# A change to a kernel

A Trainium2 kernel in raw Bass. Each change is traced through the code before it is run; then its result is given, and at the end why.

## The inputs

From the reference program:

~~~python
D_MODEL = 2048
BATCH = 1
SEQ = 512
DEPTH = 1
CTX_LEN = 256
GRID_W = 64
S5_WIDTH = 1024
S5_GROUP = 16
S5_GROUPS = S5_WIDTH // S5_GROUP
S5_STATE = 64
HY_WIDTH = 1024
HY_BANDS = 16
HY_POS_DIM = 1 + 2 * HY_BANDS
HY_HIDDEN = 64
HY_DECAY_TARGET = 1e-2
HY_FAST_PCT = 0.3
HY_SLOW_PCT = 1.5
SHORT_CONV = 3
D_FF = -(-8 * D_MODEL // (3 * 256)) * 256
IN_COLS = S5_WIDTH + 3 * HY_WIDTH + 2 * D_MODEL
N_ADA = 6
EPS = 1e-6
DT_MIN = 1e-3
DT_MAX = 1e-1
kernel_name = "hybrid_s5_hyena_prefix_dit_block"
~~~

The reference program's inputs, by name, type and shape:

~~~text
x: float32 [1, 512, 2048]
c: float32 [1, 2048]
ctx: float32 [1, 256, 2048]
c_ctx: float32 [2048]
w_ada: float32 [1, 2048, 12288]
b_ada: float32 [1, 12288]
norm_mix: float32 [1, 2048]
w_in: float32 [1, 2048, 8192]
s5_a_re: float32 [1, 2, 64, 64]
s5_a_im: float32 [1, 2, 64, 64]
s5_log_dt: float32 [1, 2, 64]
s5_b_re: float32 [1, 2, 64, 64, 16]
s5_b_im: float32 [1, 2, 64, 64, 16]
s5_c_re: float32 [1, 2, 64, 16, 64]
s5_c_im: float32 [1, 2, 64, 16, 64]
s5_d: float32 [1, 1024]
w_glu: float32 [1, 1024, 4096]
hy_conv_w: float32 [1, 3, 3072]
hy_conv_b: float32 [1, 3072]
hy_f1_w: float32 [1, 33, 64]
hy_f1_b: float32 [1, 64]
hy_f1_freq: float32 [1, 64]
hy_f2_w: float32 [1, 64, 64]
hy_f2_b: float32 [1, 64]
hy_f2_freq: float32 [1, 64]
hy_f3_w: float32 [1, 64, 2048]
hy_decay: float32 [1, 2, 1024]
hy_bias: float32 [1, 1024]
w_hy_out: float32 [1, 1024, 2048]
w_out: float32 [1, 2048, 2048]
norm_ffn: float32 [1, 2048]
w_ffn_in: float32 [1, 2048, 11264]
w_ffn_out: float32 [1, 5632, 2048]
norm_f: float32 [2048]
~~~

## The kernel

This version passes the check below. Parts that the changes do not touch are left out, as marked.

~~~python
import math
import numpy as np
import concourse.bass as bass
from concourse import mybir
P = 128
D = 2048
SEQ = 512
CTX = 256
GRID = 64
S5W = 1024
HYW = 1024
STATE = 64
# ... lines 13 to 19 left out
ST = S5W // P
NPAIR = S5W // 32
NDQ = 2 * NPAIR
NG = S5W // GROUP
NDG = 2 * NG
NS = NG // 4
# ... lines 26 to 30 left out
QTILES = DFF // P // 4
# ... lines 32 to 35 left out
N_IN = 2 * 64
N_MRG = 3 * KT
N_OUT = 2 * KT
H_MRG = N_IN
H_OUT = H_MRG + N_MRG
N_HU = H_OUT + N_OUT
U_K = 4
U_H = 8
U_G = 32
SCAN_H = 18
# ... lines 46 to 51 stand in the diff
PLACE = [ORDER.index(m) for m in range(KT)]
F_IN = 4 * QTILES
F_Q = F_IN + 2 * KT
F_CUT = 6 * P
N_FFN = N_HU + 4 * F_Q
# ... lines 57 to 62 left out
MUL, ADD, SUB = ALU.mult, ALU.add, ALU.subtract
# ... lines 64 to 70 left out
        self.eng, self.sem, self.base, self.k = eng, sem, 0, 0
# ... lines 72 to 79 left out
def block_kernel(nc, vecs_d, w_ac_d, w_ar_d, w_in_d, w_glu_d, w_hy_d, w_out_d, w_fi_d, w_fo_d, x_d, ctx_d,
# ... lines 81 to 84 left out
    def at(name, off_kb, shape, dt=F32):
        return nc.alloc_sbuf_tensor_at(name, shape, dt, offset=base + int(off_kb * kb))
# ... lines 87 to 92 left out
    silu_c = at("silu_c", o, [P, KT, 2]); o += 32 * 4 / kb
# ... lines 94 to 149 left out
    TL = [at(f"toeplitz{j}", 202.25 + 2 * j, [P, 4, P]) for j in range(2)]
# ... lines 151 to 153 left out
    uT_hi = at("uT_hi", 24, [P, 4, CW], F32R)
    uT_lo = at("uT_lo", 28, [P, 4, CW], F32R)
    tf_hi = at("tf_hi", 158, [P, 2, 4, CW], F32R)
    tf_lo = at("tf_lo", 166, [P, 2, 4, CW], F32R)
    tf_raw = at("tf_raw", 166, [P, 2, 4, CW])
    tg_hi = at("tg_hi", 62, [P, 2, 2, 2, CW], F32R)
    tg_lo = at("tg_lo", 70, [P, 2, 2, 2, CW], F32R)
    tg_raw = at("tg_raw", 70, [P, 2, 2, 2, CW])
    spec = at("spectrum", 78, [P, 2, 2, CW])
    odd = [at(f"odd_part{j}", 82 + 2 * j, [P, 2, CW]) for j in range(2)]
    yf = [at(f"y_fold{j}", 86 + 4 * j, [P, 2, 2, CW]) for j in range(2)]
    Y_hi = at("Y_hi", 94, [P, 2, 2, 2, CW], F32R)
    Y_lo = at("Y_lo", 102, [P, 2, 2, 2, CW], F32R)
    part = at("glu_part", 110, [P, N_FILL, SEQ])
    kfr = [at(f"kf_in{j}", 40 + 4 * j, [P, 2, 2, CW]) for j in range(2)]
    ca, cb = at("by_a", 32, [P, 2, 2, CW]), at("by_b", 36, [P, 2, 2, CW])
    cy = [at(f"cy{j}", pow_at + 2 * j, [P, SEQ]) for j in range(2)]
    sg = at("glu_gate", pow_at + 4, [P, SEQ])
    y_st = [at(f"y_st{c}", 24 + 4 * c, [P, 2, CH, NC_LAT]) for c in range(4)]
    yg_hi = at("yg_hi", 174, [P, ST, SEQ], F32R)
    yg_lo = at("yg_lo", 190, [P, ST, SEQ], F32R)
# ... lines 175 to 181 stand in the diff
    mg_hi = at("mg_hi", 62, [P, KT, SEQ], F32R)
    mg_lo = at("mg_lo", 94, [P, KT, SEQ], F32R)
# ... lines 184 to 194 left out
    ps = [nc.alloc_psum_tensor(f"ps{j}", [P, 512], F32) for j in range(8)]
# ... lines 196 to 198 left out
    def sem(name):
        return nc.alloc_semaphore(name)
# ... lines 201 to 205 left out
    am_in = [sem(f"ada_mix_loaded{j}") for j in range(3)]
    am_used, am_row, am_cmb, ada1_used = (sem(n) for n in
# ... lines 208 to 214 stand in the diff
    s_silu = sem("silu_c_ready")
    acc1_red, acc1_mod = sem("ada1_acc_reduced"), sem("ada1_coef_ready")
# ... lines 217 to 228 left out
    hy_free, uh_rd, x0_rd, uh_out, x0_out = (sem(n) for n in
        ("hy_free", "uh_ready", "x0_ready", "uh_stored", "x0_stored"))
# ... lines 231 to 237 stand in the diff
    rec_dn = sem("scan_done")
    xr_rd, l_ps, ld_rd, l_out, y_ps, y_ev, y_out = (sem(n) for n in
        ("xr_ready", "lags_psum", "lags_ready", "lags_stored", "y_psum", "y_ready", "y_stored"))
    y_in = [sem(f"y_loaded{j}") for j in range(2)]
    gel, ygh, ygl = (sem(n) for n in ("gelu_ready", "yg_hi_ready", "yg_lo_ready"))
    uh_in, x0_in, tf_in, tg_in = ([sem(f"{n}_loaded{j}") for j in range(2)] for n in ("uh", "x0", "tf", "tg"))
    tb_hi, tb_lo = sem("table_hi_ready"), sem("table_lo_ready")
    ut_ps, ut_h, ut_l = sem("uT_psum"), sem("uT_hi_ready"), sem("uT_lo_ready")
    pq_ps, pq_ev, k_in = sem("spec_psum"), sem("spec_free"), [sem(f"kf_in{j}") for j in range(2)]
    yv, yh, yl = sem("Y_ready"), sem("Y_hi_ready"), sem("Y_lo_ready")
    cv_ps, cv_out, od_cp, oh, ol = (sem(n) for n in ("conv_psum", "conv_gated", "odd_copied", "hyo_hi_ready", "hyo_lo_ready"))
    gt_in = [sem(f"gates_loaded{j}") for j in range(2)]
    m_sg, m_free, m_sum, m_hi, m_lo = (sem(n) for n in
# ... lines 251 to 261 left out
    def w_slice(n):
        if n < H_MRG:
            return w_in_d[n // 2][:, HU * (n % 2):HU * (n % 2) + HU]
        if n < H_OUT:
            m, r = PARTS[n - H_MRG]
            return w_hy_d[m] if r == 2 else w_glu_d[m][:, HU * r:HU * r + HU]
        m, r = (n - H_OUT) // 2, n % 2
# ... lines 269 to 275 left out
    def width(n):
        r = (n - N_HU) % F_Q - F_IN
# ... lines 278 to 283 stand in the diff
        def _(sp):
            def x_in(g):
                sp.dma_start(x_raw[:, 4 * g:4 * g + 4, :], x_d[:, 4 * g:4 * g + 4, :]).then_inc(s_x[g], 16)
            def ada_mix(c):
                if c >= 3:
                    sp.wait_ge(am_used, c - 2)
                sp.dma_start(ada[c % 3][:, :, :, :].rearrange("p j s m -> p (j s m)"), w_ac_d[c]).then_inc(am_in[c % 3], 16)
            def tab_in(c):
                sp.dma_start(tab_f[c][:, :, :], tabk_d[c].rearrange("p (t k) -> p t k", t=4)).then_inc(s_tabf[c], 16)
            def weights(n):
                if n >= 3:
                    sp.wait_ge(w_used, n - 2)
                sp.dma_start(hw_raw[slot(n)][:, :], w_slice(n)).then_inc(w_ld[slot(n)], 16)
            sp.dma_start(filt[:, :], filt_d).then_inc(s_filt, 16)
            sp.dma_start(vecs[:, :], vecs_d).then_inc(s_vec, 16)
            ada_mix(0)
            sp.dma_start(hyb[:, :], hyb_d).then_inc(s_dec, 16)
            sp.dma_start(decay[:, :], decay_d.to_broadcast([P, 2 * HYW])).then_inc(s_dec, 16)
            sp.dma_start(f3w[:, :], f3w_d).then_inc(s_f3w, 16)
# ... lines 303 to 309 left out
            sp.dma_start(ident[:, :], ident_d).then_inc(s_id, 16)
# ... lines 311 to 314 left out
            sp.wait_ge(s_squ, 2 * KT)
# ... lines 316 to 321 left out
            def gates_in(i):
                if i >= 2:
                    sp.wait_ge(m_sum, i - 1)
                sp.dma_start(gT[i % 2][:, :, :], gates_v[:, ORDER[i]].rearrange("g p t -> p g t")).then_inc(gt_in[i % 2], 16)
            for j in range(2 * N_FILL):
                weights(H_MRG + j)
            for b in range(2):
                sp.wait_ge(g_st[b], 16 * KT)
            sp.wait_ge(pq_ps, 8)
            for i in range(2):
                gates_in(i)
            n = H_MRG + 2 * N_FILL
# ... lines 334 to 339 left out
            def ffn_weights(f):
                n = N_HU + f
                if f == 0:
                    sp.wait_ge(m_sum, KT)
                else:
                    sp.wait_ge(w_used, n - 3)
# ... lines 346 to 352 stand in the diff
            for g in range(8):
                sp.wait_ge(o_rd, 2 * (g + 1))
                sp.dma_start(out_d[2 * g:2 * g + 2].rearrange("k p t -> p k t"),
                             xacc[:, 2 * g:2 * g + 2, :]).then_inc(s_out, 16)
            sp.wait_ge(s_out, 128)
        @block.gpsimd
        def _(pool):
# ... lines 360 to 371 left out
            def b_slot(t):
                if t >= 2:
                    pool.wait_ge(bl_rd[1], t - 1)
                pool.dma_start(b_st[t % 2][:, :, :, :, :].rearrange("p k d g h -> p (k d g h)"), s5b_d[t]).then_inc(b_in[t % 2], 16)
            def c_slot(t):
# ... lines 377 to 379 left out
                pool.dma_start(c_st[t % 2][:, :, :].rearrange("p k h -> p (k h)"), s5c_d[t]).then_inc(c_in[t % 2], 16)
# ... lines 381 to 389 stand in the diff
                if half:
# ... lines 391 to 396 left out
            for v in range(25):
# ... lines 398 to 403 left out
                if v + 2 < NS:
                    b_slot(v + 2)
            pool.wait_ge(bl_rd[1], NS)
            c_slot(0)
            c_slot(1)
            pool.wait_ge(uh_out, 16 * ST)
            def toeplitz(t):
                pool.wait_ge(ld_rd, t + 1)
                pool.dma_start(l_d[t], Lst[t % 2][:, :]).then_inc(l_out, 16)
                if t + 2 < NS:
                    c_slot(t + 2)
# ... lines 415 to 417 left out
                for g in range(4):
                    lags = bass.AP(tensor=l_d.tensor, offset=(P * t + 32 * g) * 15 * GROUP,
                                   ap=[[GROUP, CH], [15 * GROUP, GROUP], [1, P]])
                    pool.dma_start(TL[t % 2][:, g, :], lags).then_inc(t_in[t % 2], 16)
            def store_y(half):
                pool.wait_ge(y_ev, NS // 2 * (half + 1))
# ... lines 424 to 426 left out
            for t in range(NS):
                toeplitz(t)
                if t == 9:
                    store_y(0)
            pool.wait_ge(y_ps, NS)
            pool.wait_ge(uh_out, 16 * ST)
            pool.wait_ge(x0_out, 16 * ST)
            def filter_spectrum(n):
                q, p = n // 2, n % 2
                if n >= 2:
                    pool.wait_ge(yv, n - 1)
                for e in range(2):
                    pool.dma_start(kfr[p][:, e, :, :], kf_d[2 * e + p, :, :, CW * q:CW * q + CW].rearrange("s p c -> p s c")
# ... lines 440 to 456 left out
                pool.dma_start(tg_raw[:, s, :, :, :].rearrange("p f e t -> p (f e t)"), tabs_d[2 + s]).then_inc(tg_in[s], 16)
# ... lines 458 to 472 stand in the diff
            def split_hi(n):
                act.wait_ge(w_ld[slot(n)], 16 * loads[n])
                act.activation(hw_hi[slot(n)][:, 0:width(n)], hw_raw[slot(n)][:, 0:width(n)], ACT.Copy).then_inc(w_hi, 1)
            act.wait_ge(s_vec, 16)
            act.activation(silu_c[:, :, 0], vecs[:, V_C:V_C + KT], ACT.Silu)
            act.activation(silu_c[:, :, 1], vecs[:, V_CC:V_CC + KT], ACT.Silu).then_inc(s_silu, 1)
# ... lines 479 to 603 left out
            for v in range(24):
# ... lines 605 to 609 left out
                split_hi(2 * u + 2)
                if 1 <= v < 17:
                    input_matrices(v - 1)
                split_hi(2 * u + 3)
            def gate_tile(g):
                b = g % 2
                act.wait_ge(w_used, 2 * (U_G + g) + 2)
                if g >= 2:
                    act.wait_ge(g_st[b], 16 * (g // 2))
                act.activation(gst[b][:, :], ps[b][:, :], ACT.Sigmoid).then_inc(g_free, 1)
                act.wait_ge(g_free, g + 1)
                act.dma_start(gates_d[g], gst[b][:, :]).then_inc(g_st[b], 16)
            def out_states(t):
# ... lines 623 to 626 left out
                for d in range(2):
                    for a in range(2):
                        for ri in range(2):
                            src = X[64 * a:64 * a + 64, NC_CTX - 1:NCH - 1, ri, NPAIR * d + 2 * t:NPAIR * d + 2 * t + 2]
                            dst = XS[t % 2][64 * ri:64 * ri + 64, d, a::2, :]
# ... lines 632 to 639 stand in the diff
                                   ps[2 + e][:, :], ACT.Copy).then_inc(ut_h, 1)
            def gelu(c):
                if c % 2 == 0:
                    act.wait_ge(y_in[c // 2], 32)
                act.activation(yg_f[:, 2 * c:2 * c + 2, :].rearrange("p c (i j) -> p c i j", j=CH),
                               y_st[c][:, :, :, :].rearrange("p c j i -> p c i j"),
                               ACT.Gelu_apprx_tanh).then_inc(gel, 1)
            def gelu_hi(c):
                act.wait_ge(gel, c + 1)
                act.activation(yg_hi[:, 2 * c:2 * c + 2, :], yg_f[:, 2 * c:2 * c + 2, :], ACT.Copy).then_inc(ygh, 1)
# ... lines 650 to 652 left out
            for g in range(32):
                u = U_G + g
# ... lines 655 to 685 stand in the diff
                if n >= 2:
                    act.wait_ge(cv_ps, 2 * (n // 2))
                act.activation(Y_hi[:, n % 2, :, :, :], yf[n % 2][:, :, :, :], ACT.Copy).then_inc(yh, 1)
            def inverse_table(s):
                act.wait_ge(tg_in[s], 16)
                act.activation(tg_hi[:, s, :, :, :], tg_raw[:, s, :, :, :], ACT.Copy).then_inc(tb_hi, 1)
            def conv_hi(i):
                act.wait_ge(cv_out, i + 1)
                act.activation(hyo_hi[:, i, :], cy[i % 2][:, :], ACT.Copy).then_inc(oh, 1)
            def fill_gate(m):
# ... lines 696 to 702 stand in the diff
                odd_copy(2 * q + 1)
                split_hi(n + 2)
# ... lines 705 to 727 stand in the diff
                act.wait_ge(m_sum, i + 1)
                act.activation(mg_hi[:, ORDER[i], :], S1[i % 2][:, :], ACT.Copy).then_inc(m_hi, 1)
            n = H_MRG + 2 * N_FILL
            for i in range(KT):
                split_hi(n + 2)
                if i:
                    merged_hi(i - 1)
                if ORDER[i] >= N_FILL:
                    split_hi(n + 3)
                    act.wait_ge(w_used, n + 2)
                    act.activation(S0[i % 2][:, :], ps[3 * (ORDER[i] % 2) + 1][:, :], ACT.Sigmoid).then_inc(m_sg, 1)
                    split_hi(n + 4)
                n += 3 if ORDER[i] >= N_FILL else 1
            merged_hi(KT - 1)
            for m in range(KT - 1):
                split_hi(H_OUT + 2 * m + 2)
                split_hi(H_OUT + 2 * m + 3)
# ... lines 745 to 748 left out
            for f in range(3):
                split_hi(N_HU + f)
            rms_sqrt(2)
            for k in range(KT):
# ... lines 753 to 755 left out
                if k == 3:
                    split_hi(N_HU + 3)
# ... lines 758 to 788 left out
        def _(dve):
            chain = Chain(dve, dch)
            link, mark = chain.link, chain.mark
            tt, ts, stt = dve.tensor_tensor, dve.tensor_scalar, dve.scalar_tensor_tensor
            def split_lo(n):
                s, w = slot(n), width(n)
                dve.wait_ge(w_hi, n + 1)
                tt(hw_lo[s][:, 0:w], hw_raw[s][:, 0:w], hw_hi[s][:, 0:w].bitcast(F32), SUB).then_inc(w_lo, 1)
# ... lines 797 to 845 left out
            def mix_coefficients(c):
# ... lines 847 to 849 left out
                ts(mu[:, c, :], md[:, c, 2:4], 1.0, vecs[:, V_NM + c:V_NM + c + 1], ADD, MUL).then_inc(c_mod, 1)
                dve.wait_ge(c_mod, c + 1)
            def h_scaled(k):
                stt(x_raw[:, k, :], x_raw[:, k, :], mu[:, k, 0:1], rs_x[:, :], MUL, MUL).then_inc(s_hv, 1)
            def h_lo_tile(k):
                dve.wait_ge(s_hh, k + 1)
                stt(h_lo[:, k, :], x_raw[:, k, :], md[:, k, 0:1], h_hi[:, k, :].bitcast(F32), ADD, SUB).then_inc(s_hl, 1)
            def hc_scaled(k):
                if k == 0:
                    dve.wait_ge(s_squ, KT)
                stt(c_raw[:, k, :], c_raw[:, k, :], mu[:, k, 1:2], rs_c[:, :], MUL, MUL).then_inc(cv_, 1)
            def hc_lo_tile(k):
                dve.wait_ge(ch_, k + 1)
                stt(hc_lo[:, k, :], c_raw[:, k, :], md[:, k, 1:2], hc_hi[:, k, :].bitcast(F32), ADD, SUB).then_inc(cl_, 1)
# ... lines 864 to 868 left out
            def filter_fold(st):
# ... lines 870 to 873 left out
                even, odd = ps[2 * b][:, :], kf_odd[b][:, :]
                link(dve.tensor_copy(odd, ps[2 * b + 1][:, :]))
                tt(kfs[b][:, 0, :], even, odd, ADD)
                tt(kfs[b][:, 1, :], even, odd, SUB).then_inc(kf_free, 1)
# ... lines 878 to 888 left out
            for st in range(8):
# ... lines 890 to 898 left out
                if st == 4:
# ... lines 900 to 905 left out
                    for j in range(6):
                        ts(dg[:, j, :], ident[:, :], rt6[:, 4, j:j + 1], None, MUL).then_inc(s_dg, 1)
# ... lines 908 to 957 left out
            def readout_powers():
# ... lines 959 to 966 left out
                for a in range(2):
                    r = slice(64 * a, 64 * a + 64)
                    for ri in range(2):
                        dve.tensor_copy(lam8[r, 0, ri, :], l8[r, 0, a::2])
                        ts(lam8[r, 1, ri, :], l8[r, 1, a::2], (1.0, -1.0)[ri], None, MUL)
                ts(pq[64:128, 0, :, :], pq[64:128, 0, :, :], -1.0, None, MUL)
                ts(pw[0:64, 1, :, :], pw[0:64, 1, :, :], -1.0, None, MUL).then_inc(s_pow, 1)
# ... lines 974 to 988 stand in the diff
                cols = slice(N_ADA0 + 8 * g, N_ADA0 + 8 * g + 8)
                tt(mod_x[:, cols], bank[:, 400 + 8 * (g % 2):408 + 8 * (g % 2)],
                   vecs[:, V_BADA + cols.start:V_BADA + cols.stop], ADD).then_inc(acc1_mod, 1)
                dve.wait_ge(acc1_mod, g + 1)
            for u in range(U_K, U_H):
                if u == U_K:
                    pole_angles()
                split_lo(2 * u + 2)
# ... lines 997 to 1000 left out
                split_lo(2 * u + 3)
            def short_conv(t):
                c, part = t // 3, t % 3
                dst = (st_a, st_b, st_c)[part]
# ... lines 1005 to 1007 left out
                if c and part == 0:
                    dve.wait_ge(uh_out, 16 * c)
                if c and part == 2:
# ... lines 1011 to 1014 left out
                link(ts(dst[:, :], y[:, :], w[1], vecs[:, V_CB + t:V_CB + t + 1], MUL, ADD))
                link(stt(dst[:, 1:SEQ], y[:, 0:SEQ - 1], w[0], dst[:, 1:SEQ], MUL, ADD))
                stt(dst[:, 0:SEQ - 1], y[:, 1:SEQ], w[2], dst[:, 0:SEQ - 1], MUL, ADD).then_inc(hy_free, 1)
                dve.wait_ge(hy_free, t + 1)
                if part == 1:
                    tt(st_a[:, :], st_a[:, :], st_b[:, :], MUL).then_inc(uh_rd, 1)
                    dve.wait_ge(uh_rd, c + 1)
                if part == 2:
# ... lines 1023 to 1030 left out
            def input_table(t, d):
                if d == 0:
                    dve.wait_ge(b_in[t % 2], 16 * (t // 2 + 1))
# ... lines 1034 to 1045 left out
            for v in range(24):
# ... lines 1047 to 1052 left out
                if v >= SCAN_H:
                    if v == SCAN_H:
                        dve.wait_ge(xs_ev, NS)
# ... lines 1056 to 1058 left out
                if v < NS:
# ... lines 1060 to 1062 left out
            def readout_table(t, d):
                if d == 0:
                    dve.wait_ge(c_in[t % 2], 16 * (t // 2 + 1))
# ... lines 1066 to 1085 left out
            def transposed_u(q):
                for e in range(2):
                    dve.wait_ge(ut_h, 2 * q + e + 1)
                    tile = (slice(None), slice(2 * e, 2 * e + 2), slice(None))
                    tt(uT_lo[tile].rearrange("p t c -> p (t c)"), ps[2 + e][:, :],
                       uT_hi[tile].rearrange("p t c -> p (t c)").bitcast(F32), SUB).then_inc(ut_l, 1)
            def gelu_lo(c):
                dve.wait_ge(ygh, c + 1)
                for k in range(2 * c, 2 * c + 2):
                    tt(yg_lo[:, k, :], yg_f[:, k, :], yg_hi[:, k, :].bitcast(F32), SUB).then_inc(ygl, 1)
# ... lines 1096 to 1101 stand in the diff
                if g < P3:
                    s0 = scanned + 7 * g
# ... lines 1104 to 1106 left out
                if 0 <= g - P3 - 1 < NS:
                    lags(g - P3 - 1)
# ... lines 1109 to 1119 stand in the diff
                        tt(tf_lo[:, s, :, :], tf_raw[:, s, :, :], tf_hi[:, s, :, :].bitcast(F32), SUB).then_inc(tb_lo, 1)
                if g < P3:
# ... lines 1122 to 1126 left out
            def spectrum_products(n):
                q, p = n // 2, n % 2
                even, o = ps[2 + 2 * p][:, :].rearrange("p (s c) -> p s c", s=2), odd[p][:, :, :]
                dve.wait_ge(pq_ps, n + 1)
                dve.wait_ge(od_cp, n + 1)
                if n:
                    dve.wait_ge(yv, n)
                tt(spec[:, 0, :, :], even, o, ADD)
                tt(spec[:, 1, :, :], even, o, SUB).then_inc(pq_ev, 1)
                dve.wait_ge(pq_ev, n + 1)
                dve.wait_ge(k_in[p], 32 * (q + 1))
                kr, ki = (kfr[p][:, :, s, :].unsqueeze(2).to_broadcast([P, 2, 2, CW]) for s in range(2))
# ... lines 1139 to 1145 left out
                tt(yf[p][:, 1, :, :], ca[:, 0, :, :], ca[:, 1, :, :], SUB).then_inc(yv, 1)
            def spectrum_lo(n):
                dve.wait_ge(yh, n + 1)
                tt(Y_lo[:, n % 2, :, :, :], yf[n % 2][:, :, :, :], Y_hi[:, n % 2, :, :, :].bitcast(F32), SUB).then_inc(yl, 1)
            def inverse_table(s):
                dve.wait_ge(tb_hi, 3 + s)
                tt(tg_lo[:, s, :, :, :], tg_raw[:, s, :, :, :], tg_hi[:, s, :, :, :].bitcast(F32), SUB).then_inc(tb_lo, 1)
# ... lines 1153 to 1162 left out
            def conv_lo(i):
                dve.wait_ge(oh, i + 1)
# ... lines 1165 to 1171 stand in the diff
                split_lo(n + 2)
                if q:
                    conv_products(2 * q - 2)
# ... lines 1175 to 1199 stand in the diff
                conv_lo(i)
            def merge(i, n):
                m, a, s = ORDER[i], S0[i % 2], S1[i % 2]
                if m >= N_FILL:
                    b = 3 * (m % 2)
                    dve.wait_ge(m_sg, N_FILL + sum(o >= N_FILL for o in ORDER[:i + 1]))
                    link(tt(s[:, :], ps[b][:, :], a[:, :], MUL))
                    v, hy = s, ps[b + 2]
                else:
                    v, hy = part[:, m, :], ps[7]
# ... lines 1210 to 1212 left out
                tt(a[:, :], hy[:, :], gT[i % 2][:, 1, :], MUL).then_inc(m_free, 1)
                dve.wait_ge(m_free, N_FILL + i + 1)
                tt(s[:, :], s[:, :], a[:, :], ADD).then_inc(m_sum, 1)
            def merged_lo(i):
                dve.wait_ge(m_hi, i + 1)
                tt(mg_lo[:, ORDER[i], :], S1[i % 2][:, :], mg_hi[:, ORDER[i], :].bitcast(F32), SUB).then_inc(m_lo, 1)
# ... lines 1219 to 1239 stand in the diff
            merge(KT - 1, n)
            merged_lo(KT - 1)
# ... lines 1242 to 1245 left out
            def residual(m):
                dve.wait_ge(w_used, H_OUT + 2 * m + 2)
                stt(xacc[:, m, :], ps[6 + m % 2][:, :], mod_x[:, 2 * KT + m:2 * KT + m + 1], xacc[:, m, :],
# ... lines 1249 to 1251 left out
            for m in range(KT):
                n = H_OUT + 2 * m
                if m < KT - 1:
                    split_lo(n + 2)
                if m in (1, 6, 11):
                    ada_mod((2, 3, 4)[m // 5], ps[0])
# ... lines 1258 to 1260 left out
                    dve.wait_ge(s_pos, 32)
                if m % 4 == 0:
# ... lines 1263 to 1272 stand in the diff
            ada_mod(5, ps[0])
            link(stt(mul_f[:, :], mod_x[:, 4 * KT:5 * KT], 1.0, vecs[:, V_NF:V_NF + KT], ADD, MUL))
            split_lo(N_HU + 1)
            residual(KT - 1)
            dve.sem_inc(s_acc, 1)
            def rstd_tokens(v):
                a, b, c, e = (rt[:, j, :] for j in range(4))
                dve.wait_ge(s_ss, v)
                link(ts(a, ps[6][:, 0:4], 1.0 / D, EPS, MUL, ADD))
# ... lines 1282 to 1285 left out
                link(ts(e, e, -0.5, 1.5, MUL, ADD))
                link(tt(rt[:, 4, :], e, c, MUL))
                for j in range(4):
                    ts(ct[3][:, P * j:P * j + P], ident[:, :], rt[:, 4, j:j + 1], None, MUL).then_inc(s_dg, 1)
                dve.wait_ge(s_rsb, v - 1)
            rstd_tokens(2)
            def scaled(k):
                if k >= 2:
                    dve.wait_ge(s_hl, KT + k - 1)
                stt(ct[1 + k % 2][:, :], xacc[:, k, :], mul_f[:, k:k + 1], ps[6][:, :], MUL, MUL).then_inc(s_hm, 1)
            scaled(0)
            for k in range(KT):
# ... lines 1298 to 1300 left out
                stt(h2_lo[:, k, :], ct[1 + k % 2][:, :], mod_x[:, 3 * KT + k:3 * KT + k + 1],
                    h2_hi[:, k, :].bitcast(F32), ADD, SUB).then_inc(s_hl, 1)
                if k == 2:
                    split_lo(N_HU + 2)
                if k == 5:
                    split_lo(N_HU + 3)
# ... lines 1307 to 1314 left out
            def down(q, m):
                dve.wait_ge(w_used, N_HU + F_Q * q + F_IN + 2 * m + 2)
# ... lines 1317 to 1359 left out
            for m in range(KT):
                stt(xacc[:, m, :], xacc[:, m, :], vecs[:, V_NO + m:V_NO + m + 1], ps[6][:, :], MUL, MUL).then_inc(o_rd, 1)
        @block.tensor
        def _(pe):
            mm = pe.matmul
            def product(out, wh, wl, xh, xl, nk, first=True, last=True):
                for k in range(nk):
                    mm(out, wh(k), xh(k), start=first and k == 0, stop=False)
                    mm(out, wh(k), xl(k), start=False, stop=False)
                    ins = mm(out, wl(k), xh(k), start=False, stop=last and k == nk - 1)
                return ins
# ... lines 1371 to 1375 left out
            def sums(k):
                pe.wait_ge(s_sq, k + 1)
                bank, w = (5, CTX) if k < KT else (4, SEQ)
# ... lines 1379 to 1486 left out
            def ada_columns(g, bank):
                pe.wait_ge(ada1_used, 16 * (g + 1))
                for j in range(8):
                    ins = mm(bank[:, 400 + 8 * (g % 2) + j:401 + 8 * (g % 2) + j], accm[g % 2][:, P * j:P * j + P],
                             ones[:, 0:1], start=True, stop=True)
                ins.then_inc(acc1_red, 1)
            def half_unit(n, out, xh, xl, k0, first, last, nk=ST, each=None):
                pe.wait_ge(w_lo, n + 1)
                wh, wl = w_tile(hw_hi[slot(n)]), w_tile(hw_lo[slot(n)])
                for k in range(nk):
                    if each is not None:
                        pe.wait_ge(each[0], (each[1][k0 + k] if each[1] is PLACE else each[1] + k0 + k) + 1)
                    mm(out, wh(k), xh[:, k0 + k, :], start=first and k == 0, stop=False)
                    mm(out, wh(k), xl[:, k0 + k, :], start=False, stop=False)
                    ins = mm(out, wl(k), xh[:, k0 + k, :], start=False, stop=last and k == nk - 1)
                ins.then_inc(w_used, 1)
# ... lines 1503 to 1537 left out
            for v in range(24):
# ... lines 1539 to 1542 left out
                half_unit(2 * u, ps[u % 2][:, :], h_hi, h_lo, 0, True, False)
                if 1 <= v < 17:
                    input_transposes(v - 1)
                half_unit(2 * u + 1, ps[u % 2][:, :], h_hi, h_lo, ST, False, True)
# ... lines 1547 to 1559 left out
            def chunk_outputs(t):
                pe.wait_ge(xr_rd, t + 1)
                pe.wait_ge(t_in[t % 2], 64 * (t // 2 + 1))
# ... lines 1563 to 1569 left out
                    ins = mm(out, TL[t % 2][:, g, :], U8[:, 4 * t + g, NC_CTX:], start=False, stop=True)
# ... lines 1571 to 1579 stand in the diff
                                               uh[:, 2 * q + c, 2 * P * t + e:2 * P * t + 2 * P:2], ident[:, :])
                    ins.then_inc(ut_ps, 1)
# ... lines 1582 to 1594 stand in the diff
                for p in range(2):
# ... lines 1596 to 1603 stand in the diff
                    ins.then_inc(pq_ps, 1)
            def inverse(q):
                pe.wait_ge(yl, 2 * q + 2)
                for c in range(2):
# ... lines 1608 to 1610 left out
                    for e in range(2):
                        for s in range(2):
                            ins = product(ps[6 + c][:, CW * e:CW * e + CW], lambda f: Y_hi[:, f, e, s, P * c:P * c + P],
                                          lambda f: Y_lo[:, f, e, s, P * c:P * c + P], lambda f: tg_hi[:, s, f, e, :],
# ... lines 1615 to 1624 stand in the diff
                if q == 1:
# ... lines 1626 to 1632 left out
            inverse(3)
# ... lines 1634 to 1642 stand in the diff
                    n += 1
                    continue
                pe.wait_ge(m_free, N_FILL + PLACE[m - 2] + 1 if m >= N_FILL + 2 else N_FILL)
                half_unit(n, ps[b][:, :], yg_hi, yg_lo, 0, True, True)
                half_unit(n + 1, ps[b + 1][:, :], yg_hi, yg_lo, 0, True, True)
                if i == 0:
                    pe.wait_ge(ol, 8)
                half_unit(n + 2, ps[b + 2][:, :], hyo_hi, hyo_lo, 0, True, True)
                n += 3
            for m in range(KT):
                n, out = H_OUT + 2 * m, ps[6 + m % 2][:, :]
                if m >= 2:
                    pe.wait_ge(o_free, m - 1)
                if m == 1:
                    ada_columns(2, ps[0])
                if m == 5:
                    pe.wait_ge(acc1_mod, 3)
                    ada_columns(3, ps[0])
                if m == 10:
                    pe.wait_ge(acc1_mod, 4)
                    ada_columns(4, ps[0])
                if m == 15:
                    pe.wait_ge(acc1_mod, 5)
                    ada_columns(5, ps[0])
                each = (m_lo, PLACE) if m == 0 else None
                half_unit(n, out, mg_hi, mg_lo, 0, True, False, each=each)
                half_unit(n + 1, out, mg_hi, mg_lo, ST, False, True, each=each)
# ... lines 1670 to 1680 left out
            for j in range(4):
                pe.wait_ge(w_lo, N_HU + j + 1)
# ... lines 1683 to 1692 left out
            for q in range(4):
# ... lines 1694 to 1708 left out
                for m in range(KT):
# ... lines 1710 to 1712 left out
                    each = (fl_rd, QTILES * q) if m == 0 else None
# ... lines 1714 to 1716 left out
def tables():
# ... lines 1718 to 1720 left out
    rows = (np.arange(SEQ // GRID, dtype=f32)[None, :] * omega[:, None]).astype(f32)
# ... lines 1722 to 1741 left out
    return postab, np.ascontiguousarray(feats.T), negt, tabs, tabk, np.eye(P, dtype=f32)
# ... lines 1743 to 1827 left out
~~~

## The check

Each version is built for the chip and then run in the instruction-level simulator with its race detector on. The run must end, and the outputs must be finite and agree with the reference within bounds. A version can fail by a data race, a semaphore race, a deadlock, NaN or inf, wrong values, a read of memory that it has not written, or a refusal by the build. The simulator fills memory that was never written with NaN and refuses most reads of bytes that still belong to an earlier tile.

## Change 1, to the kernel above

~~~diff
--- before.py
+++ after.py
@@ -46,6 +46,8 @@
 P3 = 10
 CW = 256
 N_FILL = 6
+BANK = (0, 1, 5)
+N_WIDE = 96
 ORDER = [m for j in range(N_FILL) for m in (N_FILL + j, j)] + list(range(2 * N_FILL, KT))
 PARTS = [(m, r) for m in range(N_FILL) for r in range(2)] + [
     (m, r) for m in ORDER for r in (range(3) if m >= N_FILL else (2,))]
@@ -175,7 +177,7 @@
     yg_f = at("yg_f", 190, [P, ST, SEQ])
     hyo_hi = at("hyo_hi", 126, [P, ST, SEQ], F32R)
     hyo_lo = at("hyo_lo", 142, [P, ST, SEQ], F32R)
-    ada1m = [at(f"ada1m_{j}", 24 + 4 * j, [P, 1024]) for j in range(2)]
+    ada1m = [at(f"ada1m_{j}", (24, 28, 40, 44)[j], [P, 1024]) for j in range(4)]
     accm = [at(f"accm{j}", 32 + 4 * j, [P, 1024]) for j in range(2)]
     ct = [at(f"ct{j}", pow_at + 2 * j, [P, 512]) for j in range(4)]
     rt = at("rstd_tok", 61.5, [P, 7, 4])
@@ -208,7 +210,6 @@
         ("ada_mix_used", "ada_rows_ready", "ada_columns_psum", "ada1_used"))
     s_rsp, s_rs, c_mod, cv_, ch_, cl_ = (sem(n) for n in
         ("rstd_psum", "rstd_ready", "mod_coef_ready", "hc_scaled", "hc_hi_ready", "hc_lo_ready"))
-    ada1_in = [sem(f"ada1_loaded{j}") for j in range(2)]
     w_ld = [sem(f"hw_loaded{s}") for s in range(4)]
     w_hi, w_lo, w_used = sem("hw_hi_ready"), sem("hw_lo_ready"), sem("hw_used")
     dch = sem("dve_chain")
@@ -231,7 +232,8 @@
     g_free = sem("gate_free")
     g_st = [sem(f"gate_stored{j}") for j in range(2)]
     s_pow = sem("powers_ready")
-    b_in, c_in, t_in = ([sem(f"{n}_loaded{j}") for j in range(2)] for n in ("b_slot", "c_slot", "toeplitz"))
+    b_in, c_in, t_in = ([sem(f"{n}_loaded{j}") for j in range(2)] for n in ("b_slot_or_ada1_b", "c_slot", "toeplitz"))
+    ada1_in = [sem("ada1_loaded0"), sem("ada1_loaded1"), b_in[0], b_in[1]]
     bl_rd = [sem(f"blam_ready{d}") for d in range(2)]
     cl_rd = [sem(f"clam_ready{d}") for d in range(2)]
     bl_tr, mt_rd, xs_ps, xs_ev = (sem(n) for n in ("blam_transposed", "m_in_ready", "x_psum", "x_stored"))
@@ -278,6 +280,11 @@
         return HU if n < N_HU or r < 0 else (F_CUT, UNIT2 - F_CUT)[r % 2]
     def slot(n):
         return n % 3 if n < N_HU else (3, 1, 2, 0)[(n - N_HU) % 4]
+    def row_slot(r):
+        return r % 4 if r < N_WIDE else r % 2
+    def row_loads(r):
+        s = row_slot(r)
+        return sum(row_slot(i) == s for i in range(r + 1)) + (NS // 2 if s >= 2 else 0)
     loads = [sum(slot(i) == slot(n) for i in range(n + 1)) for n in range(N_FFN)]
     with nc.Block() as block:
         @block.sync
@@ -346,7 +353,8 @@
                 sp.dma_start(hw_raw[slot(n)][:, 0:width(n)], ffn_slice(f)).then_inc(w_ld[slot(n)], 16)
             for n in range(H_OUT, N_HU):
                 weights(n)
-                if n == H_OUT + 4:
+                if n == N_HU - 2:
+                    sp.wait_ge(ada1_used, N_WIDE)
                     ffn_weights(0)
             for f in range(1, 4 * F_Q):
                 ffn_weights(f)
@@ -381,9 +389,9 @@
             b_slot(0)
             b_slot(1)
             def ada_in(r):
-                if r >= 2:
-                    pool.wait_ge(ada1_used, r - 1)
-                pool.dma_start(ada1m[r % 2][:, :], w_ar_d[r]).then_inc(ada1_in[r % 2], 16)
+                if r >= 4:
+                    pool.wait_ge(ada1_used, r - (3 if r < N_WIDE + 2 else 1))
+                pool.dma_start(ada1m[row_slot(r)][:, :], w_ar_d[r]).then_inc(ada1_in[row_slot(r)], 16)
             for half in range(2):
                 for b in range(2):
                     pool.wait_ge(u_out[b], 32 * (half + 1))
@@ -458,15 +466,17 @@
             for n in range(2, 8):
                 filter_spectrum(n)
             pool.wait_ge(pq_ps, 8)
-            for r in range(52):
+            for r in range(62):
+                if 2 <= r < 4:
+                    pool.wait_ge(yv, 5 + r)
                 ada_in(r)
             pool.wait_ge(w_used, H_OUT)
             pool.dma_start(postab2[:, :, :], postab_d).then_inc(s_pos, 16)
             for g in range(4):
                 pool.dma_start(xacc[:, 4 * g:4 * g + 4, :], x_d[:, 4 * g:4 * g + 4, :]).then_inc(xa_in[g], 16)
-                for r in range((52, 60, 72, 84)[g], (60, 72, 84, 96)[g]):
+                for r in range((62, 68, 80, 92)[g], (68, 80, 92, N_WIDE)[g]):
                     ada_in(r)
-            for r in range(96, 128):
+            for r in range(N_WIDE, 128):
                 ada_in(r)
         @block.scalar
         def _(act):
@@ -632,8 +642,7 @@
                             ins = act.activation(dst if d == 0 else dst[:, :, ::-1], src.rearrange("p c q -> p q c"), ACT.Copy)
                 ins.then_inc(xr_rd, 1)
             def transposed_u(q):
-                if q:
-                    act.wait_ge(pq_ps, 2 * q)
+                act.wait_ge(*((pq_ps, 2 * q) if q else (gel, 2)))
                 for e in range(2):
                     act.wait_ge(ut_ps, 2 * q + e + 1)
                     act.activation(uT_hi[:, 2 * e:2 * e + 2, :].rearrange("p t c -> p (t c)"),
@@ -655,31 +664,35 @@
                 if g == 1:
                     act.wait_ge(x0_out, 16 * ST)
                     act.wait_ge(hy_free, 24)
-                if g:
+                if g and g < 31:
                     gate_tile(g - 1)
+                if g == 30:
+                    gelu(0)
+                if g == 31:
+                    gelu(3)
+                    transposed_u(0)
+                    gelu_hi(0)
+                    gelu_hi(1)
                 split_hi(2 * u + 2)
                 if g == 30:
-                    for c in range(4):
-                        gelu(c)
+                    gelu(1)
+                    gelu(2)
                 if g == 31:
-                    for c in range(2, 4):
-                        gelu_hi(c)
-                    transposed_u(0)
+                    gelu_hi(2)
+                    gelu_hi(3)
                 split_hi(2 * u + 3)
                 if g == 29:
                     for s in range(2):
                         forward_table(s)
-                if g == 30:
-                    for c in range(2):
-                        gelu_hi(c)
                 if 0 <= g - P3 < 16:
                     out_states(g - P3)
+            gate_tile(30)
             gate_tile(31)
             def odd_copy(n):
                 act.wait_ge(pq_ps, n + 1)
                 if n >= 2:
                     act.wait_ge(pq_ev, n - 1)
-                act.activation(odd[n % 2][:, :, :].rearrange("p s c -> p (s c)"), ps[3 + 2 * (n % 2)][:, :],
+                act.activation(odd[n % 2][:, :, :].rearrange("p s c -> p (s c)"), ps[3][:, :],
                                ACT.Copy).then_inc(od_cp, 1)
             def spectrum_hi(n):
                 act.wait_ge(yv, n + 1)
@@ -696,7 +709,7 @@
                 act.wait_ge(w_used, H_MRG + 2 * m + 2)
                 if m:
                     act.wait_ge(m_free, m)
-                act.activation(sg[:, :], ps[1][:, :], ACT.Sigmoid).then_inc(m_sg, 1)
+                act.activation(sg[:, :], ps[BANK[(2 * m + 1) % 3]][:, :], ACT.Sigmoid).then_inc(m_sg, 1)
             for q in range(4):
                 n = H_MRG + 3 * q
                 odd_copy(2 * q)
@@ -705,23 +718,20 @@
                 if q < 3:
                     transposed_u(q + 1)
                 spectrum_hi(2 * q)
-                if q == 0:
-                    inverse_table(0)
-                else:
-                    conv_hi(2 * q - 2)
-                split_hi(n + 3)
-                if q:
-                    conv_hi(2 * q - 1)
-                else:
-                    inverse_table(1)
-                spectrum_hi(2 * q + 1)
+                for e in range(2):
+                    if q:
+                        conv_hi(2 * q - 2 + e)
+                    else:
+                        inverse_table(e)
                 if q % 2:
                     fill_gate(3 * q // 2)
-                    split_hi(n + 4)
+                spectrum_hi(2 * q + 1)
+                split_hi(n + 3)
+                if q % 2 == 0:
+                    fill_gate(3 * q // 2)
+                split_hi(n + 4)
+                if q % 2:
                     fill_gate(3 * q // 2 + 1)
-                else:
-                    split_hi(n + 4)
-                    fill_gate(3 * q // 2)
             conv_hi(6)
             conv_hi(7)
             def merged_hi(i):
@@ -974,15 +984,15 @@
                 dve.wait_ge(s_pow, 1)
             def ada_row(r):
                 g, k = r // 16, r % 16
-                dve.wait_ge(ada1_in[r % 2], 16 * (r // 2 + 1))
+                dve.wait_ge(ada1_in[row_slot(r)], 16 * row_loads(r))
                 a = accm[g % 2][:, :]
                 if k == 0:
                     if g >= 2:
                         dve.wait_ge(acc1_red, g - 1)
-                    ins = ts(a, ada1m[r % 2][:, :], silu_c[:, k:k + 1, 0], None, MUL)
+                    ins = ts(a, ada1m[row_slot(r)][:, :], silu_c[:, k:k + 1, 0], None, MUL)
                 else:
                     dve.wait_ge(ada1_used, r)
-                    ins = stt(a, ada1m[r % 2][:, :], silu_c[:, k:k + 1, 0], a, MUL, ADD)
+                    ins = stt(a, ada1m[row_slot(r)][:, :], silu_c[:, k:k + 1, 0], a, MUL, ADD)
                 ins.then_inc(ada1_used, 1)
             def ada_mod(g, bank):
                 dve.wait_ge(acc1_red, g + 1)
@@ -1096,6 +1106,8 @@
             scanned = 1 + 5 * (24 - SCAN_H)
             for g in range(32):
                 u = U_G + g
+                if g == 31:
+                    transposed_u(0)
                 split_lo(2 * u + 2)
                 if g == 0:
                     short_conv(23)
@@ -1109,11 +1121,9 @@
                 if 0 <= g - P3 - 2 < NS:
                     outputs(g - P3 - 2)
                 if g == 31:
-                    transposed_u(0)
-                split_lo(2 * u + 3)
-                if g == 31:
                     for c in range(4):
                         gelu_lo(c)
+                split_lo(2 * u + 3)
                 if g == 29:
                     for s in range(2):
                         dve.wait_ge(tb_hi, s + 1)
@@ -1165,7 +1175,7 @@
                 tt(hyo_lo[:, i, :], cy[i % 2][:, :], hyo_hi[:, i, :].bitcast(F32), SUB).then_inc(ol, 1)
             def fill_product(m):
                 dve.wait_ge(m_sg, m + 1)
-                tt(part[:, m, :], ps[0][:, :], sg[:, :], MUL).then_inc(m_free, 1)
+                tt(part[:, m, :], ps[BANK[2 * m % 3]][:, :], sg[:, :], MUL).then_inc(m_free, 1)
             for q in range(4):
                 n = H_MRG + 3 * q
                 spectrum_products(2 * q)
@@ -1175,25 +1185,22 @@
                     conv_products(2 * q - 1)
                 if q < 3:
                     transposed_u(q + 1)
-                spectrum_lo(2 * q)
                 spectrum_products(2 * q + 1)
-                if q:
-                    conv_lo(2 * q - 2)
-                else:
-                    inverse_table(0)
-                split_lo(n + 3)
-                if q:
-                    conv_lo(2 * q - 1)
-                else:
-                    inverse_table(1)
-                spectrum_lo(2 * q + 1)
                 if q % 2:
                     fill_product(3 * q // 2)
-                    split_lo(n + 4)
+                spectrum_lo(2 * q)
+                for e in range(2):
+                    if q:
+                        conv_lo(2 * q - 2 + e)
+                    else:
+                        inverse_table(e)
+                spectrum_lo(2 * q + 1)
+                split_lo(n + 3)
+                if q % 2 == 0:
+                    fill_product(3 * q // 2)
+                split_lo(n + 4)
+                if q % 2:
                     fill_product(3 * q // 2 + 1)
-                else:
-                    split_lo(n + 4)
-                    fill_product(3 * q // 2)
             for i in range(6, 8):
                 conv_products(i)
             for i in range(6, 8):
@@ -1219,21 +1226,21 @@
             n, row = H_MRG + 2 * N_FILL, 0
             for i in range(KT):
                 full = ORDER[i] >= N_FILL
+                last = row + (5 if full and i < 14 else 4 if full else 2)
                 split_lo(n + 2)
+                ada_row(row)
                 if i:
                     merge(i - 1, n)
-                for e in range(2):
-                    ada_row(row + e)
                 if full:
+                    ada_row(row + 1)
                     split_lo(n + 3)
                 if i:
                     merged_lo(i - 1)
-                if full:
-                    for e in range(2, 4):
-                        ada_row(row + e)
-                row += 4 if full else 2
-                if i in (7, 13):
-                    ada_mod((i - 7) // 6, ps[6])
+                for r in range(row + 1 + full, last):
+                    ada_row(r)
+                row = last
+                if i in (7, 11):
+                    ada_mod((i - 7) // 4, ps[6])
                 if full:
                     split_lo(n + 4)
                 n += 3 if full else 1
@@ -1263,10 +1270,10 @@
                     dve.wait_ge(xa_in[m // 4], 16)
                 add_position(xacc, postab2, m).then_inc(s_xp, 1)
                 dve.wait_ge(s_xp, KT + m + 1)
-                rows = 4 if m < 2 else 3 if m < 14 else 0
-                for e in range(rows):
-                    ada_row(row + e)
-                row += rows
+                last = min(row + (3 if m < 10 else 2), N_WIDE)
+                for r in range(row, last):
+                    ada_row(r)
+                row = last
                 if m < KT - 1:
                     split_lo(n + 3)
             split_lo(N_HU)
@@ -1571,9 +1578,9 @@
                 ins.then_inc(y_ps, 1)
             def transpose_u(q):
                 pe.wait_ge(uh_in[q // 2], 16)
-                if q:
-                    pe.wait_ge(pq_ev, 2 * q - 1)
                 for e in range(2):
+                    if q:
+                        pe.wait_ge(*((od_cp, 2 * q) if e else (pq_ev, 2 * q - 1)))
                     for t in range(2):
                         for c in range(2):
                             ins = pe.transpose(ps[2 + e][:, CW * t + P * c:CW * t + P * c + P],
@@ -1582,13 +1589,13 @@
             for g in range(32):
                 u = U_G + g
                 pe.wait_ge(*((hy_free, 23 + g) if g < 2 else (g_free, g - 1)))
+                if g == 31:
+                    transpose_u(0)
                 half_unit(2 * u, ps[u % 2][:, :], h_hi, h_lo, 0, True, False)
                 if 0 <= g - P3 - 1 < NS:
                     lags(g - P3 - 1)
                 if 0 <= g - P3 - 2 < NS:
                     chunk_outputs(g - P3 - 2)
-                if g == 31:
-                    transpose_u(0)
                 half_unit(2 * u + 1, ps[u % 2][:, :], h_hi, h_lo, ST, False, True)
             def spectrum(q):
                 pe.wait_ge(ut_l, 2 * q + 2)
@@ -1596,8 +1603,10 @@
                     if q:
                         pe.wait_ge(pq_ev, 2 * q + p - 1)
                     for e in range(2):
+                        if e and q + p:
+                            pe.wait_ge(od_cp, 2 * q + p)
                         for s in range(2):
-                            ins = product(ps[2 + 2 * p + e][:, CW * s:CW * s + CW],
+                            ins = product(ps[3 if e else 2 + 2 * p][:, CW * s:CW * s + CW],
                                           lambda t: tf_hi[:, s, 2 * e + t, P * p:P * p + P],
                                           lambda t: tf_lo[:, s, 2 * e + t, P * p:P * p + P],
                                           lambda t: uT_hi[:, 2 * e + t, :], lambda t: uT_lo[:, 2 * e + t, :], 2)
@@ -1615,10 +1624,12 @@
                                           lambda f: tg_lo[:, s, f, e, :], 2, first=s == 0, last=s == 1)
                     ins.then_inc(cv_ps, 1)
             def fill(j):
-                m, r = j // 2, j % 2
-                if r == 0:
-                    pe.wait_ge(*((m_free, m) if m else (g_free, 32)))
-                half_unit(H_MRG + j, ps[r][:, :], yg_hi, yg_lo, 0, True, True, each=(ygl, 0) if j == 0 else None)
+                m, bank = j // 2, ps[BANK[j % 3]]
+                if j == 0:
+                    pe.wait_ge(g_free, 32)
+                elif j >= 3:
+                    pe.wait_ge(m_free, m if j % 2 else m - 1)
+                half_unit(H_MRG + j, bank[:, :], yg_hi, yg_lo, 0, True, True, each=(ygl, 0) if j == 0 else None)
             pe.wait_ge(tb_lo, 2)
             for q in range(4):
                 spectrum(q)
@@ -1634,9 +1645,9 @@
             n = H_MRG + 2 * N_FILL
             for i, m in enumerate(ORDER):
                 b = 3 * (m % 2)
-                if i in (6, 12):
+                if i in (6, 10):
                     pe.wait_ge(cv_out, 8)
-                    ada_columns((i - 6) // 6, ps[6])
+                    ada_columns((i - 6) // 4, ps[6])
                 if m < N_FILL:
                     pe.wait_ge(*((m_free, N_FILL + PLACE[m - 1] + 1) if m else (cv_out, 8)))
                     half_unit(n, ps[7][:, :], hyo_hi, hyo_lo, 0, True, True)
~~~

### Trace

1. Inventory, in diff order.
 - BANK=(0,1,5) and N_WIDE=96 are added. `ada1m` goes to four 4 KiB tiles at 24, 28, 40, 44 KiB. `ada1_in` becomes its two semaphores plus `b_in[0]`, `b_in[1]`, with `row_slot` and `row_loads`.
 - SP: `ffn_weights(0)` moves to n == N_HU-2 behind `ada1_used` 96.
 - Pool: ring depth 4, `yv` waits for r=2,3, and new row ranges.
 - ACT: `transposed_u(0)` waits `gel` 2; g=30/31 work is reordered; `odd_copy` reads ps[3]; gates use BANK; the q loop is reordered.
 - DVE: row slots, g=31 order, q loop order, row distribution, `ada_mod` at i=7,11.
 - PE: `transpose_u(0)` earlier; odd spectrum always in ps[3] with `od_cp` waits; fills rotate over three banks; `ada_columns` at i=6,10.

2. Ring release. Row r reuses the slot of r-4, so `ada1_used` must be r-3: r=4 waits 1, r=61 waits 58. At the narrowing, r=96 (slot 0) follows row 92 and waits 93; r=97 follows 93 and waits 94; r=98 follows 96 and waits 97, since `r < N_WIDE + 2` is false. All three match.

3. Load counts. NG=64 and NS=16, so each `b_in` parity holds 8 loads = 128 before the rows. Row 2 waits 16*(1+8)=144, row 6 waits 160. Could an earlier b_slot increment satisfy row 2? No: all b loads total 128. Could a row load satisfy an old b wait? Pool passes `pool.wait_ge(bl_rd[1], NS)` long before row 2.

4. Bytes under the tiles. Slots 0,1 lie on uT_hi/uT_lo; Pool waits `pq_ps` 8. Slots 2,3 lie on kfr[0], kfr[1]. Row 2 waits `yv` 7 (products(6), the last kfr[0] reader) and row 3 waits `yv` 8 (products(7)). gT, S0, S1 and hw slot 3 have addresses in lines left out. SP's `wait_ge(ada1_used, N_WIDE)` puts the slot-3 load behind the last row in slots 2,3.

5. Rows. Full i<14 take 5, full i≥14 take 4, the others 2: i=0..11 gives 42, i=13 ends at 52, i=15 at 60. Then three per m up to m=9 gives 90, and two each end at 96 in m=12. Does SP's wait at N_HU-2 lock? DVE at m=12 needs only units up to H_OUT+27, while SP is holding H_OUT+31. No cycle.

6. Pool ranges against xacc. xacc group 1 follows ada_in(67), which needs 64 used; DVE has 72 before m=4. Group 2 follows row 79 (needs 76; 84 before m=8). Group 3 follows row 91 (needs 88; 94 before m=12). These meet `xa_in` in time. Row 61 is loaded before the `w_used` H_OUT wait, and the merge loop uses only rows 0..59.

7. Column sums. PE i=6 needs 16 rows, reached in DVE i=4; `ada_mod(0)` at i=7 waits for its reduction. PE i=10 needs 32, reached in i=8 (rows 28..32). Can `ada_columns(1)` write ps[6] while `ada_mod(0)` reads it? Row 31 comes after `ada_mod(0)`, which itself waits on `acc1_mod`, so `ada1_used` 32 orders them. Row 32 waits `acc1_red` 1 and row 48 (i=13) waits 2, given at i=10. Later, row 80 at m=6 follows `ada_mod(3)`, and columns(5) at m=15 needs 96, reached at m=12.

8. Odd bank ps[3]. spectrum(0): p=0 writes ps2, ps3; p=1 writes ps4, then ps3 after `od_cp` 1, which is odd_copy(0). For q=1, p=0, `ut_l` 4 covers the transposed data in ps3 and `od_cp` 2 the older copy. transpose_u(1) writes ps2 after `pq_ev` 1 and ps3 after `od_cp` 2. spectrum p=1 reuses ps4 after `pq_ev` 2q. ACT issues both odd copies before its transposed_u, so these waits can be met.

9. Fills. j=3 reuses bank 0 (product 0) and waits `m_free` 1; j=4 reuses bank 1 (gate 0), waits 1, and product 0 follows gate 0; j=5 reuses bank 5 (product 1) and waits 2; j=11 reuses bank 5 (j=8, product 4) and waits 5. Gate index (2m+1)%3 and product index 2m%3 agree with j%3. Bank 5 no longer receives spectra. Merge tile m=7 writes ps3..5 after `m_free` 6.

10. Does the fill order lock? In q=1, gate(1) needs fill 3, which needs product(0) at the end of DVE q=0. Fill 5 needs product(1), which sits after conv_products and thus after inverse(0). PE lines 1626-1632 are left out. The older fill(4) already waited `m_free` 2, with product(1) behind conv_products, so inverse(0) has to precede fill(4) there, and fill 5 comes later still. In q=3, product(4) needs fill 9, which needs product(3) from q=2. No cycle shows.

11. Moved spectrum work. products(2q+1) writes yf[1] while spectrum_lo(2q) later reads yf[0]: separate tiles. conv_lo of both i precedes the next conv_products, keeping cy intact. DVE inverse_table(0), (1) still precede spectrum_lo(1), so `yl` 2 covers tg_lo. sg is rewritten only after `m_free` m.

12. g=30/31. uT_hi covers y_st[0] and uT_lo covers y_st[1]. Is gelu finished with them? ACT waits `gel` 2 before transposed_u(0), and DVE writes uT_lo after `ut_h`. DVE later waits `ygh` 4 before products overwrite y_st[2], y_st[3]. gelu order 0,1,2,3 matches the `gel` c+1 waits. gelu(0) now precedes split_hi(2u+2), but gate_tile(29) has already waited for the same unit.

13. PE at g=31 waits `g_free` 30, given by gate_tile(29), which read ps1. gate_tile(30) reads ps0 after the loop, and fill(0) waits `g_free` 32. Old contents of ps2/ps3 were consumed by ACT in the v loop; DVE waits `xs_ev` NS there, so the `w_lo` wait at g=30 covers that. The loader of `uh_in` is left out; nothing printed ties it to unit 126.

14. Weighing. No printed line yields a fault. The riskiest new access is the row-2/3 load over kfr, closed by `pool.wait_ge(yv, 5 + r)`. Next is single-bank ps[3], closed by the `od_cp` waits. Residual risk lies in hidden addresses near 40-48 KiB and the hidden PE fill order. The forecast is a pass.

Verdict before the run: it passes the check (chance of passing: 82 in 100).

### Result

The version passed the check. It also gave the right result on a Trainium2 chip.

## Why change 1 passed

A near version failed with a data race:

~~~text
RaceCondition: Single-core race (core 0)
WRITE(ada1m_2_186) without proper synchronization with prior op READ(kf_in0_168) which is DVE instruction #1117, but this WRITE is only synchronized with DVE instructions through #1107. The current op is SDMA packets on SWDGE queue 0 (qPoolDynamic) engines 0,1,2,3,4,5,6,7,8,9,10,11,12,13,14,15 (#201 on engine 0).
Prior Instruction I-6451 : DVE TensorTensor wait:S[kf_in0]>=128 out=[dt.float32@by_a_170_set:[[1024, 128], [1, 1024]]] in=[dt.float32@spectrum_160_set:[[1024, 128], [1, 1024]], dt.float32@kf_in0_168_set:[[1024, 128], [512, 2], [0, 2], [1, 256]]] op=AluOpType.mult 
[cut]
~~~

From that version to this one:

~~~diff
--- before.py
+++ after.py
@@ -468,4 +468,6 @@
             pool.wait_ge(pq_ps, 8)
             for r in range(62):
+                if 2 <= r < 4:
+                    pool.wait_ge(yv, 5 + r)
                 ada_in(r)
             pool.wait_ge(w_used, H_OUT)
~~~

The riskiest access is the load of rows 2 and 3. `ada1m[2]` at 40 and `ada1m[3]` at 44 lie exactly on `kfr[0]` and `kfr[1]`, whose last readers are `spectrum_products(6)` and `spectrum_products(7)`. `ada_in` gives no wait for r below 4. The preceding `pool.wait_ge(pq_ps, 8)` is a PE count; PE's last spectrum needs only `pq_ev` 6 from the product stage, so it does not show that DVE has read `kfr` in products 6 and 7.

`pool.wait_ge(yv, 5 + r)` closes this. Row 2 waits for 7, raised by the last instruction of products(6); row 3 waits for 8, raised by products(7).

The near version lacks only those two lines. Its message names that pair: the WRITE to `ada1m_2` against a DVE multiply reading `kf_in0` with `S[kf_in0]>=128`. Since `k_in[p]` is awaited at `32 * (q + 1)`, 128 means q=3, which is products(6). The write was synchronised with DVE only through #1107, while the read is #1117. The pair for `kf_in1` is likely exposed in the same way, but the message does not name it.

The deciding rule comes from the code and the message: a DMA over a buffer that a compute engine has read must be ordered after the last read, here by a wait on a count that the reading engine raises after it. This version also gave the right result on the chip.

The trace in hindsight. Step 4 decided it: it places slots 2 and 3 on `kfr` and pairs `yv` 7 and 8 with products(6) and products(7), the first of which the near version's message confirms. 

Step 10 rests partly on the left-out PE lines that place the fills, and step 4 leaves the address of weight slot 3 and of `gT`, `S0` and `S1` unseen. Step 13 rests on left-out lines for the loader of `uh_in` and for which banks the chunk outputs use. The clean run settles the doubts about fill order and overlaps near 40 to 48 KiB for the simulator; the right result on the chip agrees.

To carry over. When a prefetch ring gains slots placed over another buffer, check the first load of each new slot, which the ring's own release wait skips. It needs a wait on the count raised after that buffer's last read, not on an earlier stage's count from another engine.
